# A change to a kernel

A Trainium2 kernel in raw Bass. Each change is traced through the code before it is run; then its result is given, and at the end why.

## The inputs

From the reference program:

~~~python
D_MODEL = 2048
BATCH = 1
SEQ = 512
DEPTH = 1
N_MIXERS = 3
HEAD_DIM = 64
N_HEADS = D_MODEL // HEAD_DIM
BRANCH = N_HEADS * HEAD_DIM
N_KV_A = N_HEADS // 8
KV_A = N_KV_A * HEAD_DIM
WINDOW = 128
BLOCK = 128
NORM_EPS = 1e-6
NEG = -1e30
A_COLS = BRANCH + 2 * KV_A + BRANCH
B_COLS = 4 * BRANCH
C_COLS = 4 * BRANCH + N_HEADS
DEPTH_2 = 2
MEM_TOKENS = 256
EPS = 1e-6
ROPE_THETA = 10000.0
Q_BLOCK = 128
MLA_HEADS = D_MODEL // 256
QK_NOPE_DIM = 128
QK_ROPE_DIM = 64
QK_HEAD_DIM = QK_NOPE_DIM + QK_ROPE_DIM
V_HEAD_DIM = 128
Q_LORA_RANK = D_MODEL // 4
KV_LORA_RANK = D_MODEL // 8
MLA_WIDTH = MLA_HEADS * V_HEAD_DIM
CONV_WIDTH = D_MODEL // 4
CONV_K = 3
MEM_HEADS = 4
MEM_HEAD_DIM = D_MODEL // 16
MEM_WIDTH = MEM_HEADS * MEM_HEAD_DIM
MIX_WIDTH = MLA_WIDTH + CONV_WIDTH + MEM_WIDTH
IN_SPLITS = (Q_LORA_RANK, KV_LORA_RANK, QK_ROPE_DIM, CONV_WIDTH, CONV_WIDTH, CONV_WIDTH, MEM_WIDTH, MIX_WIDTH)
_drawn_inputs = setup_inputs
def setup_inputs(seed=0):
    out = dict(first_inputs(seed))
    for name, value in second_inputs(seed + 1).items():
        if name != "x":
            out[name + "_2"] = value
    return out
def setup_inputs(seed=0):
    import zlib
    import numpy as np
    out = dict(_drawn_inputs(seed))
    spreads = {}
    factors = {'q_norm_g_2': 8.0, 'kv_norm_g_2': 8.0, 'mem_norm_g_2': 8.0, 'post_norm_g_2': 3.068}
    for name, (base, spread) in spreads.items():
        noise = np.random.default_rng([zlib.crc32(name.encode()), seed]).standard_normal(out[name].shape)
        drawn = base * np.exp(spread * noise) if base else spread * noise
        out[name] = __import__('jax').numpy.asarray(drawn.astype(out[name].dtype))
    for name, factor in factors.items():
        out[name] = (out[name] * factor).astype(out[name].dtype)
    return out
~~~

## The kernel

This version passes the check below. Parts that the changes do not touch are left out, as marked.

~~~python
def build(nc, xT, memT, mem, pos, gains, sinks, consts, window, w1, w2, wm, out):
    from contextlib import ExitStack
    import numpy as np
    import concourse.bass as bass
    from concourse import mybir
    F32, F32R, I32 = mybir.dt.float32, mybir.dt.float32r, mybir.dt.int32
    ACT = mybir.ActivationFunctionType
    ALU = mybir.AluOpType
    AX = mybir.AxisListType
    P = 128
    D, S, MEM = 2048, 512, 256
    KT, TB, MB = D // P, S // P, MEM // P
# ... lines 13 to 18 stand in the diff
    WO, QL, KVL, KPE, CONV, QM, HEAD = 0, 16, 20, 22, 23, 35, 39
    N2 = HEAD + 3 * MLA
    QRT, KVRT = 4, 2
    UK = QRT * 256
    UV = UK + KVRT * P
    HW = (UV + KVRT * 2 * P, UV)
    MLA_SCALE, MEM_SCALE = (128 + 64) ** -0.5, P ** -0.5
    PRE1, POST, MEMG, GL, GN = 0, 16, 64, 96, 34
    PRE, QG, KVG, TAP = 0, 16, 20, 22
    IDENT, ONES, SLOPE, FREQ, PHASE, SIGN, C_COLS = 0, 128, 256, 288, 289, 290, 291
    TWO_PI, PI = float(2 * np.pi), float(np.float32(np.pi))
# ... lines 30 to 35 left out
    def chunk1(p, i=0):
        new = isinstance(i, int) and i == 0 and p < 2
        return Chunk(i * 2 + p, p % 2, i + p // 2, None if new else 2)
# ... lines 39 to 41 left out
        slot = p % 2
# ... lines 43 to 58 left out
        slot = w % XR
# ... lines 60 to 63 left out
    with ctx:
        free = [(nc.sbuf_base + 63) // 64 * 64]
        def sb(name, cols, dt=F32, at=None):
            if at is None:
                at = free[0]
                free[0] += (cols * 4 + 63) // 64 * 64
            return nc.alloc_sbuf_tensor_at(name, [P, cols], dt, offset=at)
        raw = [sb(f"raw{s}", CW) for s in range(2)]
        hi = [sb(f"hi{s}", CW, F32R) for s in range(2)]
        lo = [sb(f"lo{s}", CW, F32R) for s in range(2)]
        h_hi, h_lo = sb("h_hi", KT * S, F32R), sb("h_lo", KT * S, F32R)
        g = sb("g", KT * S)
        m0 = free[0]
        m_hi, m_lo = sb("m_hi", KT * MEM, F32R), sb("m_lo", KT * MEM, F32R)
        m1 = m0 + 4 * KT * MEM
        m_n = sb("m_n", KT * MEM, at=m0)
        raw_m = [sb(f"raw_m{s}", CW, at=m1 + 4 * CW * s) for s in range(2)]
        a0 = free[0]
        area = sb("area", 4096)
        cst = sb("cst", C_COLS)
        gn = sb("gn", GL + LAYERS * GN)
        snk = sb("snk", 2 * PAIRS)
        cs = sb("cs", S)
        kr_hi = sb("kr_hi", S, F32R)
        r_mem = sb("r_mem", MEM)
        qr = sb("qr", S, F32R, at=free[0])
# ... lines 90 to 96 stand in the diff
        x_last = sb("x_last", KT * S, at=m0)
# ... lines 98 to 104 stand in the diff
        mv, mk = sb("mv", MB * 512, at=a0 + 8192), sb("mk", MH * MEM, at=a0 + 12288)
        qn_hi, kn_hi, v = sb("qn_hi", S, F32R, at=a0), sb("kn_hi", S, F32R, at=a0 + 2048), sb("v", TB * 256, at=a0 + 4096)
        prob2 = sb("prob2", TB * S, at=a0 + 8192)
        tz, sg = sq[:, 0:S], sq[:, S:2 * S]
        cv, cg = sq[:, 0:S], sq[:, S:2 * S]
        ident, ones = cst[:, IDENT:IDENT + P], cst[:, ONES:ONES + P]
        ms, r, nt, half = st[:, 0:4], st[:, 4:8], st[:, 8:12], st[:, 12:16]
        mx, nm, ls, es, rl = (st[:, 16 + 8 * i:24 + 8 * i] for i in range(5))
        ss = st[:, 56:58]
        acc = [ctx.enter_context(nc.psum_tensor(f"acc{s}", [P, 512], F32)) for s in range(2)]
        ov = [ctx.enter_context(nc.psum_tensor(f"ov{s}", [P, 512], F32)) for s in range(2)]
        sc = ctx.enter_context(nc.psum_tensor("sc", [P, 2048], F32))
        def bank(b, n=512, off=0):
            return sc[:, 512 * b + off:512 * b + off + n]
        def tile(t, n=S):
            return slice(t * n, (t + 1) * n) if isinstance(t, int) else bass.ds(t * n, n)
        def col(c):
            return slice(c, c + 1) if isinstance(c, int) else bass.ds(c, 1)
        def sem(name):
            return ctx.enter_context(nc.semaphore(name))
        loaded = [sem("loaded0"), sem("loaded1")]
        consts_in, pos_in, gains_in, window_in = (sem(f"{n}_in") for n in ("consts", "pos", "gains", "window"))
        x_in = [sem(f"x_in{c}") for c in range(4)]
        memrows_in, memory_in, residual_in = sem("memrows_in"), sem("memory_in"), [sem(f"residual_in{n}") for n in range(XR)]
        x_last_in = [sem(f"x_last_in{c}") for c in range(4)]
        x_stored, stored, out_stored = sem("x_stored"), sem("residual_stored"), sem("out_stored")
        waited = sem("waited")
        hi_done, lo_done, chunk_done = sem("hi_done"), sem("lo_done"), sem("chunk_done")
        evacuated = [sem("evacuated0"), sem("evacuated1")]
        squared, added, sums_done, ms_done, rs_done = (
            sem(n) for n in ("squared", "added", "sums_done", "ms_done", "rs_done"))
        x_squared, x_added = sem("x_squared"), sem("x_added")
        diag_done, r_done, norm_link, half_set = (sem(n) for n in ("diag_done", "r_done", "norm_link", "half_set"))
        normed_done, h_hi_done, h_even, h_odd = (sem(n) for n in ("normed", "h_hi_done", "h_even", "h_odd"))
        y_hi_done, y_done = sem("y_hi_done"), sem("y_done")
        mem_ss, r_mem_done = sem("mem_ss"), sem("r_mem_done")
        m_done, mem_chunk_done, mk_in = (sem(n) for n in ("m_done", "mem_chunk_done", "mk_in"))
# ... lines 142 to 147 stand in the diff
        turned1, pt1_act, pt1_dve, values1, tanh1, y1 = (
            sem(n) for n in ("turned1", "pt1_act", "pt1_dve", "values1", "tanh1", "y1"))
        lat_normed, lat_hi_done, lat_done = sem("lat_normed"), sem("lat_hi_done"), sem("lat_done")
        kr_link, kr_hi_done, conv_link, u_pad = (sem(n) for n in ("kr_link", "kr_hi_done", "conv_link", "u_pad"))
        scores_m, soft_m_link, shift_m, exp_m, probs_m, turned_m, ptm_done, values_m, om_done = (
            sem(n) for n in ("scores_m", "soft_m_link", "shift_m", "exp_m", "probs_m", "turned_m", "ptm_done", "values_m", "om_done"))
        qk_hi_done, rot_link, qr_hi_done, qk_done, v_done = (sem(n) for n in ("qk_hi_done", "rot_link", "qr_hi_done", "qk_done", "v_done"))
        scores2, soft2_link, shift2, exp2, probs2 = (sem(n) for n in ("scores2", "soft2_link", "shift2", "exp2", "probs2"))
        turned2, pt2_act, pt2_dve, values2, tanh2, y_a, y_b = (
            sem(n) for n in ("turned2", "pt2_act", "pt2_dve", "values2", "tanh2", "y_a", "y_b"))
        pe_from_one, dve_from_one = (scores1, values1, values2), (y1, om_done, y_a)
        block = ctx.enter_context(nc.Block())
        @block.sync
        def _(sp):
# ... lines 162 to 170 left out
            load(chunk1(0), w1[:, 0, :])
            load(chunk1(1), w1[:, 1, :])
            sp.dma_start(posi[:, :], pos.partition_broadcast(P)).then_inc(pos_in, 16)
            sp.dma_start(snk[:, :], sinks.partition_broadcast(P)).then_inc(window_in, 16)
            sp.dma_start(win[:, :], window).then_inc(window_in, 16)
            sp.dma_start(memrow0[:, :], mem[:, 0, :]).then_inc(memrows_in, 16)
            sp.dma_start(memrow1[:, :], mem[:, 1, :]).then_inc(memrows_in, 16)
            with sp.Fori(1, N1 // 2) as i:
                for j in range(2):
                    load(chunk1(j, i), w1[:, bass.ds(i * 2 + j, 1), :])
            with sp.Fori(0, LAYERS) as l:
# ... lines 182 to 193 left out
                with sp.Fori(0, (QL - 2) // 2) as i:
# ... lines 195 to 199 left out
                with sp.Fori(0, (HEAD - QL - 3) // 2) as i:
# ... lines 201 to 203 left out
                with sp.Fori(0, MLA // 2) as i:
# ... lines 205 to 208 left out
            with sp.Fori(1, KT // 2) as i:
# ... lines 210 to 212 left out
        def _(pool):
            def settle():
                pool.sem_inc(waited, 1)
# ... lines 216 to 222 left out
            def add_squares(no, tiles):
                add_first_squares(no)
                with pool.Fori(1, tiles // 2) as i:
# ... lines 226 to 232 left out
            pool.wait_ge(half_set, 1)
            for c in range(4):
                pool.wait_ge(x_in[c], 16)
            pool.dma_start(residual[:, 0, :], g[:, :]).then_inc(x_stored, 16)
            def h_lo_odd(t, count):
                pool.wait_ge(h_hi_done, count)
                pool.tensor_tensor(h_lo[:, tile(t)], htmp[:, tile(t % HT)], h_hi[:, tile(t)].bitcast(F32),
                                   ALU.subtract).then_inc(h_odd, 1)
            root(0)
            for t in range(1, KT, 2):
# ... lines 243 to 262 stand in the diff
                pool.wait_ge(x_last_in[w // 2], 16)
                pool.tensor_tensor(g[:, tile(t)], g[:, tile(t)], x_last[:, tile(t)], ALU.add).then_inc(x_odd, 1)
            with pool.Fori(0, LAYERS) as l:
                pool.wait_ge(y_hi_done, l * KT + KT)
                settle()
                pool.dma_start(area[:, :], memT).then_inc(memory_in, 16)
                add_squares(sq_no(l, POSTN), KT)
                root(norm_no(l, POSTN))
                add_squares(sq_no(l, PREN), KT)
                root(norm_no(l, PREN))
                for t in range(1, KT, 2):
# ... lines 274 to 283 left out
        def _(pe):
            def begin(c):
                pe.wait_ge(lo_done, c.n + 1)
                if c.back is not None:
                    pe.wait_ge(evacuated[c.slot], c.uses)
            def passes(to, w_hi, w_lo, x_hi, x_lo, first, last, w_moves=False):
                for n, (a, b) in enumerate(((w_hi, x_hi), (w_hi, x_lo), (w_lo, x_hi))):
                    a, b = (b, a) if w_moves else (a, b)
                    ins = pe.matmul(to, a, b, start=first and n == 0, stop=last and n == 2)
                return ins
            def k_tile(c, k, x_hi, x_lo, first, last):
                w, x = tile(k, P), tile(k)
                return passes(acc[c.slot][:, :], hi[c.slot][:, w], lo[c.slot][:, w], x_hi[:, x], x_lo[:, x], first, last)
# ... lines 297 to 319 left out
            def rows(c, at, tiles, to, x_hi, x_lo, n):
                pe.wait_ge(lo_done, c.n + 1)
                cols = CW // tiles
                for b in range(n // P):
                    for j in range(tiles):
                        w, x = tile(j, cols), slice((at + j) * n + b * P, (at + j) * n + (b + 1) * P)
                        ins = passes(to(b), hi[c.slot][:, w], lo[c.slot][:, w], x_hi[:, x], x_lo[:, x],
                                     at + j == 0, at + j == KT - 1, True)
# ... lines 328 to 333 left out
            def spread(no, to, n=S):
                pe.wait_ge(diag_done, no + 1)
                pe.matmul(to, ones, dg[:, 0:n], start=True, stop=True).then_inc(r_done, 1)
            for s in pe_from_one:
                pe.sem_inc(s, 1)
            pe.wait_ge(consts_in, 16)
            sums(x_added, ODD + 1)
            spread(0, bank(0))
            features_behind_h(chunk1(0), chunk1(1), 0)
            spread(1, ov[1][:, 0:MEM], MEM)
            for c in range(2):
                rows(chunk1(2 + c), c * KT // 2, KT // 2, lambda b: bank(b, 256), h_hi, h_lo, S)
# ... lines 346 to 357 stand in the diff
                for kb in range(TB):
                    for par in range(2):
                        for nxt in range(2):
                            b = kb + nxt
                            if b < TB:
                                src = par * 1024 + b * 256 + (1 - nxt) * P
                                ins = pe.transpose(bank(kb, P, par * 256 + nxt * P), prob1[:, src:src + P], ident)
                ins.then_inc(turned1, 1)
            def values_first(i):
                pe.wait_ge(pt1_act, i * 2 + 2)
                pe.wait_ge(pt1_dve, i * 2 + 2)
                pe.wait_ge(vcur_done, i * 2 + 2)
                pe.wait_ge(y1, i + 1)
                for par in range(2):
                    for kb in range(TB):
                        n = 256 if kb < TB - 1 else P
                        src = kb * 512 + par * 256
                        ins = pe.matmul(ov[par][:, kb * P:kb * P + n], vcur[:, tile(kb, P)], pt1[:, src:src + n],
                                        start=kb == 0, stop=kb == TB - 1, skip_group_check=True)
                ins.then_inc(values1, 1)
            def pair(i, first):
                features(chunk1(PAIR1, i), h_hi, h_lo, pause=6, meanwhile=None if first else lambda: turn_first(i - 1))
                if not first:
                    values_first(i - 1)
                scores_first(i)
                features(chunk1(PAIR1 + 1, i), h_hi, h_lo)
            pair(0, True)
            with pe.Fori(1, PAIRS) as i:
                pair(i, False)
            turn_first(PAIRS - 1)
            values_first(PAIRS - 1)
            def out_product(l):
                features(chunk2(l, WO), h_hi, h_lo, ready=lambda j: pe.wait_ge(y_done, l * KT + (j + 1)))
                features(chunk2(l, WO + 1), h_hi, h_lo)
                with pe.Fori(1, KT // 2) as i:
                    for p in range(2):
                        features(chunk2(l, WO + p, i, 2), h_hi, h_lo)
            with pe.Fori(0, LAYERS) as l:
                out_product(l)
                def memory_keys(c, to, meanwhile=None):
                    pe.wait_ge(mem_loaded[c % 2], l * (16 * MH) + 16 * (c // 2 + 1))
                    for k in range(KT):
                        if k == KT // 2 and meanwhile is not None:
                            meanwhile()
                        ins = pe.matmul(to, raw_m[c % 2][:, tile(k, P)], m_n[:, tile(k, MEM)], start=k == 0, stop=k == KT - 1)
                    ins.then_inc(mem_chunk_done, 1)
                def memory_values(c):
                    pe.wait_ge(mem_loaded[c % 2], l * (16 * MH) + 16 * ((MH + c) // 2 + 1))
                    for b in range(MB):
                        for j in range(KT // MH):
                            k = c * KT // MH + j
                            ins = pe.matmul(bank(2 + b), m_n[:, k * MEM + b * P:k * MEM + (b + 1) * P], raw_m[c % 2][:, tile(j)],
# ... lines 410 to 413 left out
                spread(norm_no(l, POSTN), bank(0))
                memory_keys(1, ov[1][:, MEM:2 * MEM])
                memory_keys(2, bank(1, MEM))
                memory_keys(3, bank(1, MEM, MEM))
# ... lines 418 to 421 left out
                spread(norm_no(l, PREN), bank(1))
# ... lines 423 to 430 left out
                spread(norm_no(l, QN), bank(0))
                features(chunk2(l, KPE), h_hi, h_lo)
                sums(added, sq_no(l, KVN) + (KVRT + 2))
                with pe.Fori(0, CT // 2) as i:
                    for j in range(6):
                        features(chunk2(l, CONV + j, i, 6), h_hi, h_lo)
                spread(norm_no(l, KVN), bank(1))
                def scores_mem(c):
                    ch = chunk2(l, QM + c)
                    pe.wait_ge(evacuated[ch.slot], ch.uses + 1)
                    for b in range(TB):
                        ins = pe.matmul(bank(b, MEM), qm[:, (c % 2) * S + b * P:(c % 2) * S + (b + 1) * P], mk[:, tile(c, MEM)],
                                        start=True, stop=True)
                    ins.then_inc(scores_m, 1)
                def turn_mem(c):
                    pe.wait_ge(probs_m, l * MH + (c + 1))
                    for b in range(TB):
                        for k in range(MB):
                            ins = pe.transpose(bank(b, P, k * P), prob_m[:, b * MEM + k * P:b * MEM + (k + 1) * P], ident)
# ... lines 450 to 465 left out
                def project(c, j, free_banks):
                    begin(c)
                    w_hi, w_lo = hi[c.slot], lo[c.slot]
                    def product(to, at, x, first, last, w_moves=False):
                        w = slice(at, at + (2 * P if w_moves else P))
                        return passes(to, w_hi[:, w], w_lo[:, w], m_hi[:, x], m_lo[:, x], first, last, w_moves)
                    for k in range(QRT):
                        product(acc[c.slot][:, :], k * 256, tile(KVRT + k), k == 0, k == QRT - 1)
# ... lines 474 to 476 left out
                    for k in range(QRT):
                        ins = product(bank(0), k * 256 + P, tile(KVRT + k), k == 0, k == QRT - 1)
                    for b in range(TB if j == 0 else 0):
                        for k in range(KVRT):
                            ins = product(bank(1 + b // 2, 2 * P, b % 2 * 2 * P), UV + k * 2 * P,
                                          slice(k * S + b * P, k * S + (b + 1) * P), k == 0, k == KVRT - 1, True)
                    ins.then_inc(chunk_done, 1)
                def scores_head(no, i):
                    pe.wait_ge(v_done, l * (MLA // 2) + (i + 1))
                    pe.wait_ge(qk_done, no)
                    for b in range(TB):
                        q, r64 = tile(b, P), slice(0, 64)
                        passes(bank(b), qn_hi[:, q], qn_lo[:, q], kn_hi[:, :], kn_lo[:, :], True, False)
                        pe.matmul(bank(b), qr[:, q], kr_hi[:, :], start=False, stop=False)
                        ins = pe.matmul(bank(b), qr[r64, q], kr_lo[r64, :], start=False, stop=True)
                    ins.then_inc(scores2, 1)
                def turn_head(no):
                    pe.wait_ge(probs2, no)
                    for b in range(TB):
                        for k in range(TB):
                            src = b * S + k * P
                            ins = pe.transpose(bank(b, P, k * P), prob2[:, src:src + P], ident)
# ... lines 499 to 511 left out
                def head(i, j, first=False):
                    no = l * MLA + (i * 2 + (j + 1))
                    project(chunk2(l, HEAD + 3 * j, i, 6), j, end_of_memory if first else lambda: turned_read(no - 1))
                    if first:
# ... lines 516 to 525 left out
                with pe.Fori(1, MLA // 2) as i:
# ... lines 527 to 531 left out
            spread(norm_no(LAYERS, POSTN), bank(0))
        @block.scalar
        def _(act):
            def split(c):
                act.wait_ge(loaded[c.slot], (c.uses + 1) * 16)
                if c.back is not None:
                    act.wait_ge(chunk_done, c.n + (1 - c.back))
                act.activation(hi[c.slot][:, :], raw[c.slot][:, :], ACT.Copy).then_inc(hi_done, 1)
# ... lines 540 to 544 left out
            def h_hi_tile(t, count):
                act.wait_ge(normed_done, count)
                act.activation(h_hi[:, tile(t)], htmp[:, tile(t % HT)], ACT.Copy).then_inc(h_hi_done, 1)
            def y_hi_tile(t):
                act.activation(h_hi[:, tile(t)], g[:, tile(t)], ACT.Copy).then_inc(y_hi_done, 1)
# ... lines 550 to 555 left out
            split(chunk1(0))
            split(chunk1(1))
            for t in range(KT):
                h_hi_tile(t, t + 1)
            act.wait_ge(memrows_in, 32)
            for b, rows_ in enumerate((memrow0, memrow1)):
                ins = act.activation(rows_[:, :], rows_[:, :], ACT.Square, accum_out=ss[:, b:b + 1])
            ins.then_inc(mem_ss, 1)
            for c in range(2):
                ch = chunk1(c)
                split(chunk1(2 + c))
                if c == 0:
                    act.wait_ge(mem_ss, 1)
# ... lines 569 to 577 stand in the diff
            act.activation(angle[:, 0:S], angle[:, 0:S], ACT.Sin).then_inc(sin_done, 1)
            split(chunk1(PAIR1))
            multiplied(chunk1(3))
            act.activation(vall[:, :].rearrange("p (b n) -> p b n", b=TB),
                           sc[:, :].rearrange("p (b n) -> p b n", b=TB)[:, :, 0:256], ACT.Copy).then_inc(v_in, 1)
            def turned_first(i, values_count):
                act.wait_ge(turned1, i + 1)
                act.wait_ge(values1, values_count)
                for b in range(2):
                    act.activation(pt1[:, tile(b)], bank(b), ACT.Copy).then_inc(pt1_act, 1)
            def pair(i, first):
                qc, zc = chunk1(PAIR1, i), chunk1(PAIR1 + 1, i)
                split(zc)
                if not first:
# ... lines 592 to 598 stand in the diff
                    act.activation(prob1[:, tile(n, 256)], prob1[:, tile(n, 256)], ACT.Exp,
                                   bias=nm[:, n:n + 1], accum_out=ls[:, n:n + 1])
                act.activation(es, es, ACT.Exp).then_inc(exp1, 1)
                multiplied(zc)
                act.wait_ge(evacuated[zc.slot], zc.uses)
                act.activation(tz, acc[zc.slot][:, :], ACT.Tanh, scale=0.5).then_inc(tanh1, 1)
            pair(0, True)
            with act.Fori(1, PAIRS) as i:
                pair(i, False)
            turned_first(PAIRS - 1, PAIRS)
            def y_hi_tiles(nxt, last_ready):
                with act.Fori(0, KT // 2) as t:
                    y_hi_tile(t)
                split(nxt)
                with act.Fori(KT // 2, KT - 1) as t:
# ... lines 614 to 616 left out
            act.wait_ge(y1, PAIRS)
            act.wait_ge(chunk_done, N1)
            act.wait_ge(x_stored, 16)
            y_hi_tiles(chunk2(0, WO + 1), lambda: act.wait_ge(y1, PAIRS + 1))
# ... lines 621 to 623 left out
            def output_tile(l, t, slot, c, nxt):
# ... lines 625 to 627 left out
                square(acc[c.slot][:, :], t + sq_no(l, POSTN), slot)
                act.activation(g[:, tile(t)], acc[c.slot][:, :], ACT.Copy).then_inc(evacuated[c.slot], 1)
            def output(l, more):
                output_tile(l, 0, 0, chunk2(l, WO), None)
                output_tile(l, 1, 1, chunk2(l, WO + 1), chunk2(l, WO + 2))
                with act.Fori(1, KT // 2 - (not more)) as i:
# ... lines 634 to 638 left out
            with act.Fori(0, LAYERS) as l:
# ... lines 640 to 644 left out
                def memory_keys(half_, src):
                    act.wait_ge(mem_chunk_done, l * (2 * MH) + (2 * half_ + 2))
                    act.activation(mk[:, tile(half_)], src, ACT.Copy).then_inc(mk_in, 1)
# ... lines 648 to 657 left out
                memory_keys(1, bank(1))
# ... lines 659 to 661 left out
                act.activation(mv[:, :], sc[:, 1024:2048], ACT.Copy)
                def latent(p, t, sq_at):
# ... lines 664 to 667 left out
                    square(acc[c.slot][:, :], sq_at, t % 2)
                    act.activation(g[:, tile(t)], acc[c.slot][:, :], ACT.Copy).then_inc(evacuated[c.slot], 1)
                def latent_hi(t, slot, count):
                    act.wait_ge(lat_normed, count)
                    act.activation(m_hi[:, tile(t)], htmp[:, tile(slot)], ACT.Copy).then_inc(lat_hi_done, 1)
# ... lines 673 to 681 left out
                for n in range(2):
                    ins = act.activation(kr_hi[64 * n:64 * n + 64, :], rot[0:64, :], ACT.Copy)
                ins.then_inc(kr_hi_done, 1)
                act.wait_ge(added, sq_no(l, KVN) + (KVRT + 2))
                with act.Fori(0, CT // 2) as i:
                    for j in range(2):
# ... lines 688 to 691 left out
                        act.wait_ge(evacuated[before.slot], before.uses + 1)
                        act.activation(cg, acc[c.slot][:, :], ACT.Copy).then_inc(evacuated[c.slot], 1)
# ... lines 694 to 698 left out
                def turned_mem(c):
                    act.wait_ge(turned_m, l * MH + (c + 1))
                    for b in range(TB):
                        ins = act.activation(ptm[:, :].rearrange("p (k q) -> p k q", k=MB)[:, :, tile(b, P)],
                                             bank(b, MEM).rearrange("p (k q) -> p k q", k=MB), ACT.Copy)
                    ins.then_inc(ptm_done, 1)
                for c in range(MH):
                    ch = chunk2(l, QM + c)
# ... lines 707 to 709 left out
                    multiplied(ch)
                    act.activation(qm[:, tile(c % 2)], acc[ch.slot][:, :], ACT.Copy).then_inc(evacuated[ch.slot], 1)
                    act.wait_ge(shift_m, l * MH + (c + 1))
                    for b in range(TB):
                        ins = act.activation(prob_m[:, tile(b, MEM)], bank(b, MEM), ACT.Exp, scale=MEM_SCALE,
                                             bias=nm[:, b:b + 1], accum_out=ls[:, b:b + 1])
                    ins.then_inc(exp_m, 1)
                def head(i, j, first=False, last=False):
# ... lines 718 to 720 left out
                    if first:
                        turned_mem(MH - 1)
                    multiplied(hc)
                    act.activation(kn_hi[:, :], ov[1][:, :], ACT.Copy)
                    act.activation(qn_hi[:, :], acc[hc.slot][:, :], ACT.Copy).then_inc(qk_hi_done, 1)
                    act.wait_ge(rot_link, no * 3)
                    act.activation(qr[0:64, :], rot[0:64, :], ACT.Copy).then_inc(qr_hi_done, 1)
                    if j == 0:
                        if first:
                            act.wait_ge(values_m, l * MH + MH)
                        act.wait_ge(values2, no)
                        act.activation(v[:, :], sc[:, 512:512 + TB * 256], ACT.Copy).then_inc(v_done, 1)
# ... lines 733 to 735 left out
                    act.wait_ge(evacuated[before.slot], before.uses + 1)
                    act.activation(tz, acc[ga.slot][:, :], ACT.Tanh, scale=0.5).then_inc(tanh2, 1)
# ... lines 738 to 740 left out
                    for b in range(TB):
                        ins = act.activation(prob2[:, tile(b)], bank(b), ACT.Exp, scale=MLA_SCALE,
# ... lines 743 to 745 left out
                    act.wait_ge(evacuated[ga.slot], ga.uses + 1)
                    act.activation(tz, acc[gb.slot][:, :], ACT.Tanh, scale=0.5).then_inc(tanh2, 1)
                    act.wait_ge(turned2, no)
                    for b in range(2):
                        act.activation(prob2[:, :].rearrange("p (k q) -> p k q", k=TB)[:, :, tile(b, P)],
                                       bank(b).rearrange("p (k q) -> p k q", k=TB), ACT.Copy).then_inc(pt2_act, 1)
                head(0, 0, first=True)
                head(0, 1)
                with act.Fori(1, MLA // 2 - 1) as i:
# ... lines 755 to 773 left out
        def _(dve):
            def split(c):
                dve.wait_ge(hi_done, c.n + 1)
                dve.tensor_tensor(lo[c.slot][:, :], raw[c.slot][:, :], hi[c.slot][:, :].bitcast(F32),
                                  ALU.subtract).then_inc(lo_done, 1)
            class Links:
                def __init__(self, sem_, start):
                    self.sem, self.start, self.n = sem_, start, 0
                def then(self, ins):
                    self.n += 1
                    ins.then_inc(self.sem, 1)
                    dve.wait_ge(self.sem, self.start + self.n)
            def norm(no, features_, sums_, n=TB):
                link = Links(norm_link, no * 4)
                dve.tensor_scalar(ms[:, 0:n], sums_, 1.0 / features_, EPS, ALU.mult, ALU.add).then_inc(ms_done, 1)
                dve.wait_ge(rs_done, no + 1)
                link.then(dve.tensor_tensor(nt[:, 0:n], r[:, 0:n], r[:, 0:n], ALU.mult))
                link.then(dve.tensor_tensor(nt[:, 0:n], nt[:, 0:n], ms[:, 0:n], ALU.mult))
                link.then(dve.tensor_scalar(nt[:, 0:n], nt[:, 0:n], -0.5, 1.5, ALU.mult, ALU.add))
                link.then(dve.tensor_tensor(r[:, 0:n], r[:, 0:n], nt[:, 0:n], ALU.mult))
                for b in range(n):
                    ins = dve.tensor_scalar(dg[:, tile(b, P)], ident, r[:, b:b + 1], None, ALU.mult)
# ... lines 796 to 799 left out
            def normed(to, src, gain, r_b):
                return dve.scalar_tensor_tensor(to, src, gain, r_b, ALU.mult, ALU.mult)
# ... lines 802 to 813 left out
            split(chunk1(0))
            def h_tiles(gain, r_b, before, half_before, splits=None):
                def lo_even(t):
                    dve.wait_ge(h_hi_done, before + (t + 1))
                    dve.tensor_tensor(h_lo[:, tile(t)], htmp[:, tile(t % HT)], h_hi[:, tile(t)].bitcast(F32), ALU.subtract)\
# ... lines 819 to 821 left out
                        split(splits[t])
                    if t >= HT or not isinstance(before, int):
                        dve.wait_ge((h_even, h_odd)[t % 2], half_before + (max(t - HT, -1) + 2) // 2)
                    normed(htmp[:, tile(t % HT)], g[:, tile(t)], gn[:, col(gain + t)], r_b).then_inc(normed_done, 1)
                    if t >= 2 and t % 2 == 0:
                        lo_even(t - 2)
                lo_even(KT - 2)
            dve.wait_ge(gains_in, 16)
            dve.wait_ge(r_done, 1)
            h_tiles(PRE1, bank(0), 0, 0, {4: chunk1(1)})
# ... lines 832 to 837 stand in the diff
            rope.then(dve.tensor_copy(ang, posi[:, :]))
            rope.then(dve.tensor_scalar(ang, ang, cst[:, FREQ:FREQ + 1], None, ALU.mult))
            rope.then(dve.tensor_scalar(turns[:, :], ang, 1 / TWO_PI, None, ALU.mult))
            rope.then(dve.tensor_copy(kf, turns[:, :]))
            for part in (TURN_A, TURN_B, TURN_C):
                rope.then(dve.scalar_tensor_tensor(ang, kf, -part, ang, ALU.mult, ALU.add))
            rope.then(dve.tensor_scalar(ang, ang, cst[:, PHASE:PHASE + 1], None, ALU.add))
            for op, past, turn in ((ALU.is_gt, PI, -TWO_PI), (ALU.is_lt, -PI, TWO_PI)):
                rope.then(dve.tensor_scalar(tmp, ang, past, turn, op, ALU.mult))
# ... lines 847 to 853 stand in the diff
            def softmax_first(i):
                link = Links(soft1_link, i * 5)
                dve.wait_ge(scores1, i + 2)
                for par in range(2):
                    half_ = tile(par, 1024)
                    ins = dve.scalar_tensor_tensor(prob1[:, half_], win[:, :], cst[:, col(i * 2 + (SLOPE + par))], sc[:, half_],
                                                   ALU.mult, ALU.add)
                link.then(ins)
                link.then(dve.tensor_reduce(mx, prob1[:, :].rearrange("p (n k) -> p n k", n=2 * TB), AX.X, ALU.max))
                sinks_ = [snk[:, col(i * 2 + par)] for par in range(2)]
                for par in range(2):
                    ins = dve.tensor_scalar(mx[:, tile(par, TB)], mx[:, tile(par, TB)], sinks_[par], None, ALU.max)
                link.then(ins)
                for par in range(2):
                    dve.tensor_scalar(es[:, tile(par, TB)], mx[:, tile(par, TB)], -1.0, sinks_[par], ALU.mult, ALU.add)
                dve.tensor_scalar(nm, mx, -1.0, None, ALU.mult).then_inc(shift1, 1)
# ... lines 870 to 872 left out
                for n in range(2 * TB):
                    ins = dve.tensor_scalar(prob1[:, tile(n, 256)], prob1[:, tile(n, 256)], rl[:, n:n + 1], None, ALU.mult)
                ins.then_inc(probs1, 1)
                assert link.n == 5
            def y_first(i):
                zc = chunk1(PAIR1 + 1, i)
                dve.wait_ge(values1, i + 2)
                dve.wait_ge(evacuated[zc.slot], zc.uses + 1)
                for par in range(2):
                    rows_ = slice(HD * par, HD * par + HD)
                    ins = dve.scalar_tensor_tensor(g[rows_, tile(i)], ov[par][rows_, :], 0.5, sg[rows_, :], ALU.mult, ALU.mult)
                ins.then_inc(y1, 1)
            def turned_first(i):
# ... lines 886 to 896 stand in the diff
                dve.wait_ge(tanh1, i + 1)
                dve.scalar_tensor_tensor(sg, tz, 1.0, acc[zc.slot][:, :], ALU.add, ALU.mult).then_inc(evacuated[zc.slot], 1)
            def y_lo_tile(t, count):
                dve.wait_ge(y_hi_done, count)
                dve.tensor_tensor(h_lo[:, tile(t)], g[:, tile(t)], h_hi[:, tile(t)].bitcast(F32),
                                  ALU.subtract).then_inc(y_done, 1)
            dve.wait_ge(window_in, 32)
            dve.wait_ge(x_stored, 16)
            pair(0, True)
            with dve.Fori(1, PAIRS) as i:
                pair(i, False)
            turned_first(PAIRS - 1)
            def y_lo_tiles(before, nxt, last):
                with dve.Fori(0, KT // 2) as t:
                    y_lo_tile(t, before + t + 1)
                split(nxt)
                with dve.Fori(KT // 2, KT - 1) as t:
# ... lines 914 to 916 left out
            y_lo_tiles(0, chunk2(0, WO + 1), lambda: y_first(PAIRS - 1))
# ... lines 918 to 923 left out
            def output(l, memory):
# ... lines 925 to 929 left out
                with dve.Fori(1, KT // 2 - (not memory)) as i:
# ... lines 931 to 935 left out
            def new_x(t, l):
                normed(g[:, tile(t)], g[:, tile(t)], gn[:, col(l * KT + (t + POST))], bank(0)).then_inc(scaled, 1)
# ... lines 938 to 947 left out
            with dve.Fori(0, LAYERS) as l:
                output(l, True)
                for c in (chunk2(l, QL), chunk2(l, QL + 1)):
                    dve.wait_ge(evacuated[c.slot], c.uses)
# ... lines 952 to 958 left out
                h_tiles(l * GN + (GL + PRE), bank(1), l * KT + KT, l * ODD + ODD)
                for j in range(1, QRT + 1):
                    split(chunk2(l, QL + j + 1))
                def latents(first, tiles, gain, r_b, before):
                    for n in range(tiles):
# ... lines 964 to 967 left out
                        normed(htmp[:, tile(n % 2)], g[:, tile(MLA + first + n)], gn[:, col(l * GN + (GL + gain + n))], r_b)\
                            .then_inc(lat_normed, 1)
                        dve.wait_ge(lat_hi_done, l * 6 + (before + n + 1))
                        x = tile(first + n)
                        dve.tensor_tensor(m_lo[:, x], htmp[:, tile(n % 2)], m_hi[:, x].bitcast(F32),
                                          ALU.subtract).then_inc(lat_done, 1)
# ... lines 974 to 977 left out
                for j in range(QRT):
                    c = chunk2(l, QL + j)
                    dve.wait_ge(evacuated[c.slot], c.uses + 1)
                latents(KVRT, QRT, QG, bank(0), 0)
                def rotate(src, sem_, start):
                    link = Links(sem_, start)
                    dve.tensor_tensor(rot[0:64, :], src[0:64, :], cs[0:64, :], ALU.mult).then_inc(sem_, 1)
                    link.n = 1
                    link.then(dve.tensor_tensor(dg[0:64, :], src[64:128, :], cs[64:128, :], ALU.mult))
# ... lines 987 to 989 left out
                rotate(acc[kc.slot], kr_link, l * 3)
                dve.wait_ge(kr_hi_done, l + 1)
                dve.tensor_tensor(kr_lo[0:64, :], rot[0:64, :], kr_hi[0:64, :].bitcast(F32), ALU.subtract)\
                    .then_inc(evacuated[kc.slot], 1)
# ... lines 994 to 998 left out
                with dve.Fori(0, CT // 2) as i:
                    for j in range(2):
# ... lines 1001 to 1006 left out
                        dve.wait_ge(evacuated[gc.slot], gc.uses + 1)
                        dve.tensor_tensor(u[:, 1:S + 1], acc[xi.slot][:, :], cg, ALU.mult).then_inc(evacuated[xi.slot], 1)
                        dve.wait_ge(evacuated[xi.slot], xi.uses + 1)
                        link.then(dve.tensor_scalar(cv, u[:, 0:S], taps[0], None, ALU.mult))
                        for n in (1, 2):
                            link.then(dve.scalar_tensor_tensor(cv, u[:, n:n + S], taps[n], cv, ALU.mult, ALU.add))
                        split(chunk2(l, CONV + 3 * j + 3, i, 6))
                        dve.wait_ge(chunk_done, gb.n + 1)
                        dve.tensor_tensor(g[:, tile(i * 2 + j)], acc[gb.slot][:, :], cv, ALU.mult)\
                            .then_inc(evacuated[gb.slot], 1)
                dve.wait_ge(r_done, norm_no(l, KVN) + 1)
                for j in range(KVRT):
                    c = chunk2(l, KVL + j)
                    dve.wait_ge(evacuated[c.slot], c.uses + 1)
                latents(0, KVRT, KVG, bank(1), QRT)
                banks = sc[:, :].rearrange("p (b n) -> p b n", b=TB)
                for c in range(MH):
# ... lines 1024 to 1033 left out
                    dve.tensor_scalar(nm[:, 0:TB], mx[:, 0:TB], -MEM_SCALE, None, ALU.mult).then_inc(shift_m, 1)
                    dve.wait_ge(exp_m, no)
                    link.then(dve.reciprocal(rl[:, 0:TB], ls[:, 0:TB]))
                    for b in range(TB):
                        ins = dve.tensor_scalar(prob_m[:, tile(b, MEM)], prob_m[:, tile(b, MEM)], rl[:, b:b + 1], None, ALU.mult)
                    ins.then_inc(probs_m, 1)
                def y_head(no, t):
                    dve.wait_ge(values2, no + 1)
                    dve.scalar_tensor_tensor(g[:, tile(t)], ov[0][:, :], 0.5, sg, ALU.mult, ALU.mult).then_inc(y_a, 1)
                def head(i, j, first=False, last=False):
# ... lines 1044 to 1049 left out
                    rotate(bank(0), rot_link, (no - 1) * 3)
                    dve.wait_ge(qk_hi_done, no)
                    dve.tensor_tensor(kn_lo[:, :], ov[1][:, :], kn_hi[:, :].bitcast(F32), ALU.subtract)
                    dve.tensor_tensor(qn_lo[:, :], acc[hc.slot][:, :], qn_hi[:, :].bitcast(F32), ALU.subtract)\
                        .then_inc(evacuated[hc.slot], 1)
                    dve.wait_ge(qr_hi_done, no)
                    dve.tensor_tensor(qr[64:128, :], rot[0:64, :], qr[0:64, :].bitcast(F32), ALU.subtract).then_inc(qk_done, 1)
                    split(gb)
                    if first:
# ... lines 1059 to 1063 left out
                    dve.scalar_tensor_tensor(sg, tz, 1.0, acc[ga.slot][:, :], ALU.add, ALU.mult).then_inc(evacuated[ga.slot], 1)
# ... lines 1065 to 1068 left out
                    dve.tensor_scalar(nm[:, 0:TB], mx[:, 0:TB], -MLA_SCALE, None, ALU.mult).then_inc(shift2, 1)
                    dve.wait_ge(exp2, no)
                    link.then(dve.reciprocal(rl[:, 0:TB], ls[:, 0:TB]))
                    for b in range(TB):
                        pr = prob2[:, tile(b)]
                        ins = dve.tensor_scalar(pr, pr, rl[:, b:b + 1], None, ALU.mult)
                    ins.then_inc(probs2, 1)
                    dve.wait_ge(tanh2, no * 2)
                    dve.scalar_tensor_tensor(dg[:, :], tz, 1.0, acc[gb.slot][:, :], ALU.add, ALU.mult).then_inc(evacuated[gb.slot], 1)
                    dve.wait_ge(evacuated[gb.slot], gb.uses + 1)
                    x = tile(h)
                    dve.scalar_tensor_tensor(g[:, x], g[:, x], 0.5, dg[:, :], ALU.mult, ALU.mult).then_inc(y_b, 1)
                    dve.wait_ge(turned2, no)
                    for b in range(2, TB):
                        dve.tensor_copy(prob2[:, :].rearrange("p (k q) -> p k q", k=TB)[:, :, tile(b, P)],
                                        bank(b).rearrange("p (k q) -> p k q", k=TB)).then_inc(pt2_dve, 1)
                head(0, 0, first=True)
                head(0, 1)
                with dve.Fori(1, MLA // 2 - 1) as i:
# ... lines 1088 to 1094 left out
            for c in (chunk2(LAYERS, KT), chunk2(LAYERS, KT + 1)):
                dve.wait_ge(evacuated[c.slot], c.uses)
# ... lines 1097 to 1100 left out
def kernel(**inputs):
# ... lines 1102 to 1105 left out
    P, D, S, MEM, KT = 128, 2048, 512, 256, 16
# ... lines 1107 to 1128 left out
    for l in range(2):
        wi, uq, ukv = a["w_in_2"][l], a["w_uq_2"][l], a["w_ukv_2"][l]
        col = lambda w, at: w[:, at:at + P]
# ... lines 1132 to 1159 left out
        np.eye(P, dtype=np.float32), np.ones((P, P), np.float32), np.broadcast_to(slopes, (P, 32)),
# ... lines 1161 to 1163 left out
    seen = (dist >= 0) & (dist < P)
# ... lines 1165 to 1182 left out
~~~

## The check

Each version is built for the chip and then run in the instruction-level simulator with its race detector on. The run must end, and the outputs must be finite and agree with the reference within bounds. A version can fail by a data race, a semaphore race, a deadlock, NaN or inf, wrong values, a read of memory that it has not written, or a refusal by the build. The simulator fills memory that was never written with NaN and refuses most reads of bytes that still belong to an earlier tile.

## Change 1, to the kernel above

~~~diff
--- before.py
+++ after.py
@@ -13,6 +13,7 @@
     EPS = 1e-6
     CW = KT * P
     HD, PAIRS, KVH = 64, 16, 4
+    HALVES = (slice(0, HD), slice(HD, 2 * HD))
     PAIR1 = 4
     N1 = PAIR1 + 2 * PAIRS
     LAYERS, MLA, MH, CT = 2, 8, 4, 4
@@ -90,7 +91,8 @@
         sqacc, sq, dg = sb("sqacc", S), sb("sq", 2 * S), sb("dg", S)
         st = sb("st", 64)
         prob1, pt1 = sb("prob1", 2048, at=m0), sb("pt1", 2048, at=m0 + 8192)
-        kdup, vall, win = sb("kdup", KVH * S, at=m1), sb("vall", TB * 256, at=m1 + 8192), sb("win", TB * 256, at=m1 + 12288)
+        k_hi_all, vall = sb("k_hi_all", KVH * S, F32R, at=m1), sb("vall", TB * 256, at=m1 + 8192)
+        win = sb("win", TB * 256, at=m1 + 12288)
         angle, posi = sb("angle", 3 * S, at=m0), sb("posi", S, I32, at=m0 + 12288)
         turns, memrow1 = sb("turns", S, I32, at=m0 + 14336), sb("memrow1", D, at=m1 + 2048)
         memrow0, sqx = sb("memrow0", D, at=a0 + 8192), sb("sqx", 4 * S, at=a0)
@@ -98,7 +100,9 @@
         prob_m = sb("prob_m", TB * MEM, at=m0 + 12288)
         qn_lo, kn_lo = sb("qn_lo", S, F32R, at=m0 + 12288), sb("kn_lo", S, F32R, at=m0 + 14336)
         kr_lo, rot = sb("kr_lo", S, F32R, at=m1 + 12288), sb("rot", S, at=m1 + 14336)
-        kcur, vcur, q1 = sb("kcur", 640, at=a0), sb("vcur", 512, at=a0 + 2560), sb("q1", S, at=a0 + 4608)
+        k_hi, k_lo = sb("k_hi", 640, F32R, at=a0), sb("k_lo", 640, F32R, at=a0 + 2560)
+        vcur, q1 = sb("vcur", 512, at=a0 + 5120), sb("q1", 2 * S, F32R, at=a0 + 7168)
+        k_lo_all = sb("k_lo_all", 2 * S, F32R, at=a0 + 11264)
         htmp, xr = sb("htmp", HT * S, at=a0), sb("xr", 2 * XR * S, at=a0)
         u = sb("u", S + 2, at=a0 + 4096)
         qm, ptm = sb("qm", 2 * S, at=a0), sb("ptm", MB * S, at=a0 + 4096)
@@ -142,6 +146,7 @@
         mem_loaded = [sem("mem_loaded0"), sem("mem_loaded1")]
         scaled, x_new, x_odd = sem("scaled"), sem("x_new"), sem("x_odd")
         rope_link, angle_done, sin_done = sem("rope_link"), sem("angle_done"), sem("sin_done")
+        k_hi_in, q_hi_done = sem("k_hi_in"), sem("q_hi_done")
         kcur_pad, kcur_done, vcur_done, v_in = sem("kcur_pad"), sem("kcur_done"), sem("vcur_done"), sem("v_in")
         scores1, soft1_link, shift1, exp1, probs1 = (
             sem(n) for n in ("scores1", "soft1_link", "shift1", "exp1", "probs1"))
@@ -243,20 +248,28 @@
                 h_lo_odd(t, t + 1)
             root(1, MB)
             pool.wait_ge(v_in, 1)
-            pool.memset(kcur[:, 0:P], 0.0).then_inc(kcur_pad, 1)
-            pool.wait_ge(kcur_pad, 1)
-            with pool.Fori(0, KVH) as n:
-                with pool.Fori(0, PAIRS // KVH) as m:
-                    i = n * (PAIRS // KVH) + m
-                    pool.wait_ge(scores1, i + 1)
-                    settle()
-                    pool.tensor_copy(kcur[:, P:P + S], kdup[:, tile(n)]).then_inc(kcur_done, 1)
-                    pool.wait_ge(values1, i + 1)
-                    settle()
-                    for dup in range(2):
-                        pool.tensor_copy(vcur[:, :].rearrange("p (b d) -> p b d", b=TB)[:, :, dup * HD:(dup + 1) * HD],
-                                         vall[:, :].rearrange("p (b d) -> p b d", b=TB)[:, :, tile(n, HD)])\
-                            .then_inc(vcur_done, 1)
+            pool.memset(k_hi[:, 0:P].bitcast(F32), 0.0).then_inc(kcur_pad, 1)
+            pool.memset(k_lo[:, 0:P].bitcast(F32), 0.0).then_inc(kcur_pad, 1)
+            pool.wait_ge(kcur_pad, 2)
+            with pool.Fori(0, KVH // 2) as n:
+                for j in range(2):
+                    with pool.Fori(0, PAIRS // KVH) as m:
+                        i = n * (2 * PAIRS // KVH) + m + j * (PAIRS // KVH)
+                        pool.wait_ge(scores1, i + 1)
+                        settle()
+                        pool.tensor_copy(k_hi[:, P:P + S], k_hi_all[:, tile(n * 2 + j)]).then_inc(kcur_done, 1)
+                        pool.tensor_copy(k_lo[HALVES[j], P:P + S], k_lo_all[HALVES[j], tile(n)]).then_inc(kcur_done, 1)
+                        pool.wait_ge(kcur_done, i * 3 + 2)
+                        settle()
+                        pool.tensor_copy(k_lo[HALVES[1 - j], P:P + S], k_lo_all[HALVES[j], tile(n)]).then_inc(kcur_done, 1)
+                        pool.wait_ge(kcur_done, i * 3 + 3)
+                        settle()
+                        pool.wait_ge(values1, i + 1)
+                        settle()
+                        for half_ in HALVES:
+                            pool.tensor_copy(vcur[:, :].rearrange("p (b d) -> p b d", b=TB)[:, :, half_],
+                                             vall[:, :].rearrange("p (b d) -> p b d", b=TB)[:, :, tile(n * 2 + j, HD)])\
+                                .then_inc(vcur_done, 1)
             def add_residual(w):
                 t = 2 * w + 1
                 pool.wait_ge(scaled, LAYERS * KT + (t + 1))
@@ -346,12 +359,13 @@
             def scores_first(i):
                 c = chunk1(PAIR1, i)
                 pe.wait_ge(evacuated[c.slot], c.uses + 1)
-                pe.wait_ge(kcur_done, i + 1)
+                pe.wait_ge(kcur_done, i * 3 + 3)
                 for b in range(TB):
                     for par in range(2):
-                        rows_ = slice(HD * par, HD * par + HD)
-                        ins = pe.matmul(bank(2 * par + b // 2, 256, b % 2 * 256), q1[rows_, tile(b, P)], kcur[rows_, b * P:b * P + 256],
-                                        start=True, stop=True)
+                        to = bank(2 * par + b // 2, 256, b % 2 * 256)
+                        q, k = tile(par * TB + b, P), slice(b * P, b * P + 256)
+                        pe.matmul(to, q1[:, q], k_hi[:, k], start=True, stop=False)
+                        ins = pe.matmul(to, q1[HALVES[par], q], k_lo[HALVES[par], k], start=False, stop=True)
                 ins.then_inc(scores1, 1)
             def turn_first(i):
                 pe.wait_ge(probs1, i + 1)
@@ -569,9 +583,8 @@
                 multiplied(ch)
                 for j in range(2):
                     for half_ in range(2):
-                        ins = act.activation(kdup[HD * half_:HD * (half_ + 1), tile(2 * c + j)],
-                                             acc[ch.slot][HD * j:HD * (j + 1), :], ACT.Copy)
-                ins.then_inc(evacuated[ch.slot], 2)
+                        ins = act.activation(k_hi_all[HALVES[half_], tile(2 * c + j)], acc[ch.slot][HALVES[j], :], ACT.Copy)
+                ins.then_inc(k_hi_in, 1)
             act.wait_ge(r_done, 2)
             act.activation(r_mem[:, :], ov[1][:, 0:MEM], ACT.Copy).then_inc(r_mem_done, 1)
             act.wait_ge(angle_done, 1)
@@ -592,7 +605,9 @@
                     turned_first(i - 1, i)
                 multiplied(qc)
                 act.wait_ge(scores1, i + 1)
-                act.activation(q1[:, :], acc[qc.slot][:, :], ACT.Copy, scale=HD ** -0.5).then_inc(evacuated[qc.slot], 1)
+                for par, half_ in enumerate(HALVES):
+                    ins = act.activation(q1[half_, tile(par)], acc[qc.slot][half_, :], ACT.Copy, scale=HD ** -0.5)
+                ins.then_inc(q_hi_done, 1)
                 split(chunk1(PAIR1 + 2, i))
                 act.wait_ge(shift1, i + 1)
                 for n in range(2 * TB):
@@ -832,6 +847,14 @@
             dve.wait_ge(mem_ss, 1)
             norm(1, D, ss, MB)
             split(chunk1(2))
+            for c in range(2):
+                ch = chunk1(c)
+                dve.wait_ge(k_hi_in, c + 1)
+                for j, half_ in enumerate(HALVES):
+                    ins = dve.tensor_tensor(k_lo_all[half_, tile(c)], acc[ch.slot][half_, :],
+                                            k_hi_all[half_, tile(2 * c + j)].bitcast(F32), ALU.subtract)
+                ins.then_inc(evacuated[ch.slot], 2)
+            split(chunk1(3))
             ang, kf, tmp = (angle[:, tile(n)] for n in range(3))
             rope = Links(rope_link, 0)
             dve.wait_ge(pos_in, 16)
@@ -847,7 +870,6 @@
                 rope.then(dve.tensor_tensor(ang, ang, tmp, ALU.add))
             below_pi = float(np.nextafter(np.float32(np.pi), np.float32(0)))
             dve.tensor_scalar(ang, ang, below_pi, -below_pi, ALU.min, ALU.max).then_inc(angle_done, 1)
-            split(chunk1(3))
             dve.wait_ge(sin_done, 1)
             rope.then(dve.tensor_scalar(cs[:, :], ang, cst[:, SIGN:SIGN + 1], None, ALU.mult))
             split(chunk1(PAIR1))
@@ -886,11 +908,20 @@
                 dve.wait_ge(turned1, i + 1)
                 for b in range(2, TB):
                     dve.tensor_copy(pt1[:, tile(b)], bank(b)).then_inc(pt1_dve, 1)
+            def q_lo(i):
+                qc = chunk1(PAIR1, i)
+                dve.wait_ge(q_hi_done, i + 1)
+                for par, half_ in enumerate(HALVES):
+                    ins = dve.scalar_tensor_tensor(q1[HALVES[1 - par], tile(par)], acc[qc.slot][half_, :], HD ** -0.5,
+                                                   q1[half_, tile(par)].bitcast(F32), ALU.mult, ALU.subtract)
+                ins.then_inc(evacuated[qc.slot], 1)
             def pair(i, first):
                 zc = chunk1(PAIR1 + 1, i)
                 split(zc)
                 if not first:
                     turned_first(i - 1)
+                q_lo(i)
+                if not first:
                     y_first(i - 1)
                 split(chunk1(PAIR1 + 2, i))
                 softmax_first(i)
~~~

### Trace

1. The hunks in order.
- `HALVES`: partition slices 0:64 and 64:128.
- `kdup` becomes `k_hi_all`, F32R, same place `m1`, 2048 columns; `vall` and `win` stay.
- `kcur`, `vcur`, `q1` become `k_hi`, `k_lo`, `vcur`, `q1` (2·S, F32R) and `k_lo_all` in `area`.
- New semaphores `k_hi_in`, `q_hi_done`.
- Pool: two pad memsets, `kcur_pad` to 2, three copies a pair on `kcur_done`.
- PE `scores_first`: waits `kcur_done >= 3i+3`, two matmuls a block into `sc`.
- ACT: writes `k_hi_all` from `acc`, increments `k_hi_in` in place of `evacuated`.
- ACT `pair`: writes two half tiles of `q1`, increments `q_hi_done`.
- DVE: forms `k_lo_all`, increments `evacuated` by 2; `split(chunk1(3))` moves up.
- The old `split(chunk1(3))` goes.
- DVE `q_lo` writes the other halves of `q1`, increments `evacuated`.

2. Layout, in bytes from `a0`: `k_hi` 0–2560, `k_lo` 2560–5120, `vcur` 5120–7168, `q1` 7168–11264, `k_lo_all` 11264–15360. `area` is 16384 bytes, so all fits and these five are disjoint. Older aliases: `memrow0` 8192–16384, `sqx` 0–8192, `htmp` from 0 over HT·2048 bytes. HT is left out. From `m1`: `k_hi_all` 0–8192, `memrow1` 2048–10240.

3. Does `k_lo_all` overwrite `memrow0` while ACT squares it? ACT increments `mem_ss` on the last of the two in-place squares, and ACT's queue is strict FIFO per the Trainium skill, "PSUM — Partial Sum Buffer". DVE has `dve.wait_ge(mem_ss, 1)` ahead of the new block. That closes it. `k_hi_all` over `memrow1` is covered by `act.wait_ge(mem_ss, 1)` at c = 0.

4. Does `k_lo_all` overwrite `htmp` before Pool's `h_lo_odd(15)` reads it? It overlaps only if HT exceeds 5. DVE waits `k_hi_in`, which follows `multiplied(ch)`; chunk 0's matmuls consume every `h_lo` tile. The bodies of `multiplied` and `features_behind_h` are left out, so the exact waits are not visible; no fault shows in the printed lines.

5. Start-up order. ACT: `split(chunk1(2))`, multiplied(0), `k_hi_in` = 1, `split(chunk1(3))`, multiplied(1), `k_hi_in` = 2, then waits `r_done >= 2`. DVE: `norm(1)`, `split(chunk1(2))`, waits `k_hi_in` 1 and 2, `split(chunk1(3))` needing `hi_done >= 4`, which ACT gave before `k_hi_in` = 2. ACT's later wait on `angle_done` comes after all of these. PE's `spread(1)` needs `norm(1)`, which precedes the block. No cycle. `evacuated[0]` and `evacuated[1]` each still gain 2, after both ACT and DVE have read `acc`; DVE's read follows ACT's through `k_hi_in`, so no bank conflict.

6. Values of K. ACT puts `acc[HALVES[j]]` into both halves of tile 2c+j. DVE writes `k_lo_all[HALVES[j], tile(c)]` = `acc[HALVES[j]]` − `k_hi_all[HALVES[j], tile(2c+j)]`, the low part of head 2c+j. All 128 partitions of both tiles get written. One input is PSUM, one SBUF, both starting at the same partition.

7. Pool indices. `i = 8n + m + 4j`: (0,0,0) gives 0, (n=0,j=1,m=0) gives 4, (1,1,3) gives 15; head 2n+j equals i // 4 as before. `kcur_done` gains 3 a trip: Pool waits 2 then 3 at i = 0, 14 then 15 at i = 4, 47 then 48 at i = 15. PE waits 3, 15, 48. Can a wait be met by the wrong increments? The third copy is issued only after 3i+2 is reached, and the next trip only after 3i+3, so each value has one meaning. Pool's reads of `k_lo_all` follow `v_in`, which follows `multiplied(chunk1(3))`, hence `lo_done >= 4` from the DVE split placed after the `k_lo_all` writes. The overwrite of `k_hi` and `k_lo` waits `scores1 >= i+1`, which with the initial 1 means scores i−1 have ended.

8. Operand legality on Pool. `pool.tensor_copy(k_lo[HALVES[1 - j], ...], k_lo_all[HALVES[j], ...])` moves 64 partitions by 64. The Trainium skill, "GPSIMD Engine Reference", says each core works on its own 16 partitions for ordinary compute, and names cross-partition movement as this engine's ability; it does not say whether a shifted `tensor_copy` is refused. The copies and the memsets through `.bitcast(F32)` write F32R tensors; the Trainium skill does not say whether that is refused. These stay open risks, with no fault shown.

9. Values of the scores. Tile `par` of `q1` holds q_hi of head `par` in `HALVES[par]` and q_lo = acc·0.125 − q_hi in the other half. `tile(par * TB + b, P)` is column par·512 + b·128, inside 1024. The first matmul contracts 128 partitions against the duplicated `k_hi`: q_hi·k_hi + q_lo·k_hi. The second adds q_hi·k_lo over 64 partitions. Key columns end at 3·128+256 = 640; columns 0–127 are the zero pads, ordered by `kcur_pad >= 2`.

10. Accumulation bits. Order b=0: banks 0, 2 at offset 0; b=1: banks 0, 2 at offset 256; b=2, 3: banks 1, 3. Each group closes before the next `start=True` in its bank, which clears bits and keeps data. Do two row tiles meet in one bank? The 64-row matmul accumulates behind a full 128-row matmul; those of par 0 write banks 0 and 1 and those of par 1 banks 2 and 3, so the two row tiles never share a bank. The same shape stands in `scores_head` with `qr[r64, q]`; for par = 1 both operands start at partition 64, matching each other.

11. Ordering of `q1`. ACT writes after `scores1 >= i+1`; DVE writes after `q_hi_done >= i+1`. PE waits `evacuated[0] >= uses+1` (3 at i = 0, 18 at i = 15), now given by `q_lo`'s last instruction, covering both writers. Within `q_lo`, par 0 reads columns 0–511 partitions 0–63 and writes 64–127; par 1 works in columns 512–1023, so the neighbours share nothing. Inputs share a start partition, only one is SBUF, and the shifted output starts on a quadrant. `q1` over `memrow0` follows `mem_ss`.

12. Cycle through `q_lo(i)`? It needs ACT past `turned_first(i-1)`, which waits `turned1 >= i` and `values1 >= i`; PE gives these in the pause of features(qc, i) and in pair i−1. PE then finishes features(qc, i), releasing `multiplied(qc)`. `values_first(i-1)` waits `y1 >= i`, given by `y_first(i-2)` in DVE's pair i−1. `y_first(i-1)` follows `q_lo(i)` and needs from another engine only `values_first(i-1)`. `vcur_done` for i−1 comes from Pool before its trip i. At i = 15 the tail is unchanged. The chain ends on every trip.

13. Later reuse of `area`: Pool's `memT` load waits `y_hi_done >= KT`, after all pairs, so `k_lo_all` and `q1` are dead by then.

14. Weighing. No race, count mismatch, unwritten read or cycle was found. The riskiest new access is the write of `k_lo_all` over `memrow0`, closed by `dve.wait_ge(mem_ss, 1)`, then the two-engine `q1`, closed by `pe.wait_ge(evacuated[c.slot], c.uses + 1)`. The remaining doubt is a build refusal of the Pool operands of step 8. The forecast is a pass.

Verdict before the run: it passes the check (chance of passing: 66 in 100).

### Result

The version failed with a data race.

~~~text
RaceCondition: Serialization hazard (Pool instruction with Q7 core 4 reading SBUF partitions 64-79 then Pool instruction with Q7 core 0 reading SBUF partitions 64-79): the earlier instruction is Pool instruction #40 and engine Pool is only synchronized with Pool instructions through #37 when the current instruction issues; two Q7 cores both reading, or both writing, the same 16 SBUF partitions at the same time can corrupt data and hang the Pool engine (seen on trn2 hardware). Make the Pool engine wait for the earlier instruction's completion before it issues the current one.
Earlier instruction:
I-573 :  PL TensorCopy out=[dt.float32r@k_hi_92_set+128:[[640, 128], [1, 512]]] in=[dt.float32r@k_hi_all_77_set:R[Pool_tmp_582][[2048, 128], [1, 512]]]  update:S[kcur_done]++1
Current instruction:
I-584 :  PL TensorCopy out=[dt.float32r@k_lo_93_set+41088:[[640, 64], [1, 512]]] in=[dt.float32r@k_lo_all_96_set:R[Pool_tmp_591][[1024, 64], [1, 512]]]  update:S[kcur_done]++1
~~~

## Trying a fix

The message pairs two Pool copies that both increment `kcur_done`. The earlier one is the 128-partition `k_hi` copy, where core 4 reads partitions 64-79. The current one writes `k_lo` at 41088 = 64*640 + 128, so it starts at partition 64: the second copy at `j` = 1, reading `k_lo_all[HALVES[1]]`. Pool cores are counted from the operand's start, so core 0 reads 64-79 there. Change 1 added this `k_lo[HALVES[j], ...]` line directly behind the `k_hi` copy, and its first wait, for `i * 3 + 2`, comes only after both. The repair must complete the `k_hi` copy first: a wait for `i * 3 + 1` between the two. The third copy and the `vcur` copies already stand behind waits for `i * 3 + 2` and `i * 3 + 3`; the other printed Pool operands start at partition 0.

~~~diff
--- before.py
+++ after.py
@@ -259,4 +259,6 @@
                         settle()
                         pool.tensor_copy(k_hi[:, P:P + S], k_hi_all[:, tile(n * 2 + j)]).then_inc(kcur_done, 1)
+                        pool.wait_ge(kcur_done, i * 3 + 1)
+                        settle()
                         pool.tensor_copy(k_lo[HALVES[j], P:P + S], k_lo_all[HALVES[j], tile(n)]).then_inc(kcur_done, 1)
                         pool.wait_ge(kcur_done, i * 3 + 2)
~~~

After `i` whole trips `kcur_done` is `3i`, and only the `k_hi` copy can bring it to `3i + 1`, so the new wait ends that copy before core numbering shifts by four. It needs nothing from another engine, so it adds no cycle, and the counts of PE and of the later Pool waits stay. The repeated `settle()` follows the neighbouring waits. The risk left is a second fault hidden behind this one, perhaps in the row-half matmuls; a pass is the likelier end. Chance of passing: 83 in 100.

The patched version passed the check.

The pass confirms that a wait between the first two `kcur_done` copies cures the fault; the patched version was not run on a chip. The wait also applies at `j` = 0, where both copies start at partition 0, use the same cores and write different tensors. Their overlap is given up there without need. The rest of change 1 stands, and no other printed place needs mending.

## Why change 1 failed

The message gives the rule: two Q7 cores reading the same 16 partitions at once is a hazard, even in different tensors. The Trainium skill, "GPSIMD Engine Reference", agrees that consecutive Pool instructions can overlap across cores. Before the change, the loop's copies all covered 128 partitions from partition 0. On trn2 such overlap has been seen to corrupt data and hang the engine; whether two cores meet depends on timing.

The trace in hindsight. Among the three copies, step 7 checked only semaphore counts: "The third copy is issued only after 3i+2 is reached". It never paired the first copy with the second, the only neighbours among the three `kcur_done` copies with no wait between them. For partitions, step 8 examined only the shifted third copy, and it took each core's 16 partitions as fixed. That is false: an unshifted copy at `HALVES[1]` does not have the same cores as a 128-partition copy. The waits around the third copy stood in the printed code, and the page that step 8 cites warns that back-to-back Pool instructions are no barrier. Step 14's "No race" is therefore false. Step 8's doubts about a refusal were unfounded: the patched version keeps the shifted copy and the F32R writes.

To carry over. When a change adds a Pool compute instruction with an operand that starts at a partition other than 0, check it against each earlier Pool instruction that no wait has yet covered, and check the later ones against it. If both read, or both write, the same partitions through operands with different start partitions, look for a wait on the earlier one's completion, even when the tensors differ.
